# A change to a kernel

A Trainium2 kernel in raw Bass. Each change is traced through the code before it is run; then its result is given, and at the end why.

## The inputs

From the reference program:

~~~python
D_MODEL = 1024
BATCH = 1
SEQ = 512
DEPTH = 2
DEC_BATCH = 8
DEC_SEQ = 4
PAST_LEN = 4096
PAGE_SIZE = 128
HG_HEADS = 4
HG_DK = 128
HG_DV = 128
GLA_HEADS = 4
GLA_DK = 64
GLA_DV = 128
GLA_RANK = 16
GLA_GATE_NORM = 16.0
ML_HEADS = 4
ML_DK = 128
ML_DV = 128
N_BRANCH = 3
BRANCH_W = 512
D_FF = 2816
CHUNK = 64
EPS = 1e-6
NEG_BIG = -1e30
_SPLIT_SIZES = (
    HG_HEADS * HG_DK, HG_HEADS * HG_DK, HG_HEADS * HG_DV, HG_HEADS * HG_DV,
    GLA_HEADS * GLA_DK, GLA_HEADS * GLA_DK, GLA_HEADS * GLA_DV, GLA_HEADS * GLA_DV,
    GLA_RANK,
    ML_HEADS * ML_DK, ML_HEADS * ML_DK, ML_HEADS * ML_DV, ML_HEADS * ML_DV,
    ML_HEADS, ML_HEADS,
    N_BRANCH * D_MODEL,
)
D_IN = int(sum(_SPLIT_SIZES))
_SPLIT_IDX = [int(v) for v in np.cumsum(_SPLIT_SIZES)[:-1]]
kernel_name = "hybrid_hgrn2_gla_mlstm_macaron_step"
_drawn_inputs = setup_inputs
def setup_inputs(seed: int = 0) -> dict:
    key = jax.random.key(seed)
    ks = jax.random.split(key, 32)
    nrm = lambda k, shape, scale: jax.random.normal(k, shape, jnp.float32) * scale
    gain = lambda k, shape: 1.0 + nrm(k, shape, 0.02)
    hd = (DEPTH, DEC_BATCH)
    return {
        "x_prompt": nrm(ks[0], (BATCH, SEQ, D_MODEL), 1.0),
        "x_sample": nrm(ks[1], (DEC_BATCH, DEC_SEQ, D_MODEL), 1.0),
        "state_hgrn": nrm(ks[2], hd + (HG_HEADS, HG_DK, HG_DV), 0.5),
        "state_gla": nrm(ks[3], hd + (GLA_HEADS, GLA_DK, GLA_DV), 1.0),
        "state_mlstm_C": nrm(ks[4], hd + (ML_HEADS, ML_DK, ML_DV), 0.5),
        "state_mlstm_n": nrm(ks[5], hd + (ML_HEADS, ML_DK), 0.5),
        "state_mlstm_m": nrm(ks[6], hd + (ML_HEADS,), 1.0),
        "ffn1_norm": gain(ks[7], (DEPTH, D_MODEL)),
        "ffn1_w_up": nrm(ks[8], (DEPTH, D_MODEL, 2 * D_FF), D_MODEL ** -0.5),
        "ffn1_w_down": nrm(ks[9], (DEPTH, D_FF, D_MODEL), D_FF ** -0.5),
        "mix_norm": gain(ks[10], (DEPTH, D_MODEL)),
        "w_in": nrm(ks[11], (DEPTH, D_MODEL, D_IN), D_MODEL ** -0.5),
        "hgrn_lb_raw": nrm(ks[12], (DEPTH, HG_HEADS * HG_DK), 0.1),
        "hgrn_out_norm": gain(ks[13], (DEPTH, HG_DV)),
        "gla_w_gate_lr": nrm(ks[14], (DEPTH, GLA_RANK, GLA_HEADS * GLA_DK), GLA_RANK ** -0.5),
        "gla_b_gate": nrm(ks[15], (DEPTH, GLA_HEADS * GLA_DK), 0.1),
        "gla_out_norm": gain(ks[16], (DEPTH, GLA_DV)),
        "mlstm_b_i": nrm(ks[17], (DEPTH, ML_HEADS), 0.1),
        "mlstm_b_f": jnp.linspace(3.0, 6.0, ML_HEADS, dtype=jnp.float32)[None, :] + nrm(ks[18], (DEPTH, ML_HEADS), 0.1),
        "mlstm_out_norm": gain(ks[19], (DEPTH, ML_DV)),
        "w_branch": nrm(ks[20], (DEPTH, N_BRANCH, BRANCH_W, D_MODEL), BRANCH_W ** -0.5),
        "w_out": nrm(ks[21], (DEPTH, D_MODEL, D_MODEL), D_MODEL ** -0.5),
        "ffn2_norm": gain(ks[22], (DEPTH, D_MODEL)),
        "ffn2_w_up": nrm(ks[23], (DEPTH, D_MODEL, 2 * D_FF), D_MODEL ** -0.5),
        "ffn2_w_down": nrm(ks[24], (DEPTH, D_FF, D_MODEL), D_FF ** -0.5),
        "final_norm": gain(ks[25], (D_MODEL,)),
    }
def setup_inputs(seed=0):
    import zlib
    import numpy as np
    out = dict(_drawn_inputs(seed))
    spreads = {}
    factors = {'ffn1_norm': 2.777,
     'hgrn_out_norm': 17.89,
     'gla_out_norm': 20.216,
     'mlstm_out_norm': 23.489,
     'ffn2_norm': 5.245,
     'final_norm': 7.84}
    for name, (base, spread) in spreads.items():
        noise = np.random.default_rng([zlib.crc32(name.encode()), seed]).standard_normal(out[name].shape)
        drawn = base * np.exp(spread * noise) if base else spread * noise
        out[name] = jnp.asarray(drawn.astype(out[name].dtype))
    for name, factor in factors.items():
        out[name] = (out[name] * factor).astype(out[name].dtype)
    return out
~~~

## The kernel

This version passes the check below. Parts that the changes do not touch are left out, as marked.

~~~python
import itertools
import numpy as np
from contextlib import ExitStack
import concourse.bass as bass
from concourse import mybir
F32, F32R, U8 = mybir.dt.float32, mybir.dt.float32r, mybir.dt.uint8
ALU = mybir.AluOpType
ACT = mybir.ActivationFunctionType
P = 128
D_MODEL, D_FF, DEPTH = 1024, 2816, 2
SEQ, DEC_B, DEC_T = 512, 8, 4
SMP = DEC_B * DEC_T
TOK = SEQ + SMP
HALF = TOK // 2
KT = D_MODEL // P
HEADS, CH = 4, 128
NCH = SEQ // CH
LEVELS = 7
S_LEVELS = 2
EPS = 1e-6
ROOT_EPS = 1e-3 * (P // 32) ** 0.5
TINY = 1e-36
HUGE = 1e37
FF_BLOCK = 8
FF_TILES = D_FF // P
FF_LAST = FF_TILES - 2 * FF_BLOCK
FFN_PIECES = 2 * FF_TILES + 3 * KT
FAST = FF_TILES // 2 - 1
FFN_TILES = FFN_PIECES - 2 * FAST
UP_AT = (2, 18, 34)
DOWN_AT = (10, 26, 40)
FAST_AT = (-1, 3, 7)
A11, S2, S1, A12, S3, S4, A22 = range(7)
HQ, SMALL, HI, HF, HG, GQ, GK, GG, GV = 0, 4, 5, 9, 13, 17, 19, 21, 25
MIX_TILES = 102
MIX_PIECES = 90
MIX_T0 = MIX_P0 = FFN_TILES
FFN2_T0, FFN2_P0 = MIX_T0 + MIX_TILES, MIX_P0 + MIX_PIECES
TILES, STREAM = FFN2_T0 + FFN_TILES, FFN2_P0 + FFN_TILES
MIX_D0 = FFN_PIECES
FFN2_D0 = MIX_D0 + MIX_PIECES
PIECES = FFN2_D0 + FFN_PIECES
G0, G1, B2, WO = 29, 61, 85, 93
ONE = 1
RING = 2
RAW = 2
assert TILES % 2 == 0 and STREAM % 2 == 0 and RING == RAW == 2
PG = {"next ffn1": 0, "mix": 8, "ffn2": 16}
P_HN, P_BG, P_BI, P_BF, P_LR = 24, 27, 29, 30, 31
NPAR = P_LR + 256
C_ID, C_DIAG, C_NEG = 0, 128, 256
C_NEGS = C_NEG + 128
C_SEL = C_NEGS + 32
C_BM = C_SEL + 512
NCONST = C_BM + 8
def scan_steps(br):
    if br < 2:
        s = [(("v", br, 0), 4), (("v", br, 1), 3), (("d", br, 0), 3), (("d", br, 1), 5)]
        s += [(("lv", br, l), 7) for l in range(1, LEVELS + 1)]
        s += [(("k", br, 0), 3), (("k", br, 1), 1), (("u", br, 0), 7)]
    else:
        s = [(("v", br, 0), 4), (("v", br, 1), 3)] + [(("a", br, h), 6) for h in range(HEADS)]
        s += [(("k", br, 0), 7), (("k", br, 1), 2), (("u", br, 0), 7), (("un", br, 0), 5), (("ns", br, 0), 1), (("den", br, 0), 5)]
    for h in range(HEADS):
        s += [(("o", br, h), 4), (("z", br, h), 8)]
    return s
def weave(tiles, steps, keep=2):
    out, n, spent = [], 0, 0
    parts = []
# ... lines 70 to 79 left out
def mixer_tiles():
    part1 = [("w", i) for i in range(37)]
    part2 = []
    for q in range(4):
        part2 += [("b", 0, 2 * q), ("b", 0, 2 * q + 1), ("ml", 4 + q)]
    part2 += [("ml", u) for u in (*range(0, 4), *range(8, 16))]
    part3 = [("g", 1, m) for m in range(KT)]
    part3 += [("b", 1, m) for m in range(4)] + [("g", 2, 0), ("b", 1, 4), ("b", 1, 5), ("g", 2, 1), ("b", 1, 6),
                                               ("b", 1, 7)] + [("g", 2, m) for m in range(2, KT)]
    part4 = [("b", 2, m) for m in range(KT)] + [("wo", m) for m in range(KT)]
    return part1 + part2 + part3 + part4
TILE_LIST = mixer_tiles()
TILE_AT = {x: t for t, x in enumerate(TILE_LIST)}
ML_AT = {t: x[1] for t, x in enumerate(TILE_LIST) if x[0] == "ml"}
GATE_AT = {G0 + m: (0, m) for m in range(KT)}
GATE_AT.update({t: x[1:] for t, x in enumerate(TILE_LIST) if x[0] == "g"})
GATE_TILE = {x: t for t, x in GATE_AT.items()}
def first_use(x):
    return x[0] != "b" or x[2] % 2 == 0 or x[1:] == (2, KT - 1)
PIECE_AT = list(itertools.accumulate(int(first_use(x)) for x in TILE_LIST))
PIECE_AT = [n - 1 for n in PIECE_AT]
# ... lines 101 to 119 left out
DRAM_AT = {p: dram_of(x) for p, x in zip(PIECE_AT, TILE_LIST)}
def mixer_order():
    def group(t0, t1):
        out = []
        for t in range(t0, t1):
            x = TILE_LIST[t]
            out.append(("branch",) + x[1:] if x[0] == "b" else ("tile", t, 0))
        return out
# ... lines 128 to 135 left out
ORDER = mixer_order()
ONE_SIDED = ("tile", "part", "branch", "out", "stab", "exps")
STEP_NO = {s: i for i, s in enumerate([s for s in ORDER if s[0] not in ONE_SIDED])}
NSTEPS = len(STEP_NO)
assert PIECE_AT[-1] == MIX_PIECES - 1 and len(TILE_LIST) == MIX_TILES - 1
class Chain:
    def __init__(self, eng, sem):
        self.eng, self.sem, self.base, self.n = eng, sem, ONE, 0
    def did(self, ins):
        ins.then_inc(self.sem, 1)
        self.n += 1
    def sync(self):
        self.eng.wait_ge(self.sem, self.base + self.n)
    def link(self, ins):
        self.did(ins)
        self.sync()
    def loop(self, reg, per):
        outer = Chain(self.eng, self.sem)
        outer.base, outer.n = self.base, self.n
        self.base, self.n = self.base + self.n + reg * per, 0
        return outer
    def end(self, outer, per, times):
        self.sync()
        assert self.n <= per, self.n
        if self.n < per:
            self.eng.sem_inc(self.sem, per - self.n)
        self.base, self.n = outer.base, outer.n + per * times
def build(nc, wst, xT, par_d, lb_d, const_d, lvm_d, fg_d, st_h, st_g, st_c, st_n, st_m,
          yT, p_h, p_g, p_c, p_n, s_h, s_g, s_c, s_n, s_m, x_keep):
    ctx = ExitStack()
    with ctx:
        top = [(nc.sbuf_base + 31) // 32 * 32]
        def sb(name, shape, dt=F32, at=None):
            size = 1 if dt == U8 else 4
            for d in shape[1:]:
                size *= d
            if at is None:
                at = top[0]
                top[0] += (size + 31) // 32 * 32
            return nc.alloc_sbuf_tensor_at(name, shape, dt, offset=at), at
# ... lines 176 to 218 left out
        vts, vts_at = sb("vts", [2 * SMP, 4, P])
        kts, _ = sb("kts", [2 * SMP, 4, P])
        sst = [sb("sst0", [P, DEC_B, P])[0], sb("sst1", [P, DEC_B, P], at=tmp_at)[0]]
        rows, _ = sb("rows", [P, 6, TOK], at=gates_at)
        glr, _ = sb("glr", [16, TOK], at=gates_at + 6 * TOK * 4)
        oh = [sb("ohA", [P, 4, TOK], F32R, a_at)[0], sb("ohB", [P, 4, TOK], F32R, b_at)[0]]
        olo = [sb("olA", [P, 4, TOK], F32R, a_at + 8 * TOK * 4)[0], sb("olB", [P, 4, TOK], F32R, b_at + 8 * TOK * 4)[0]]
        Ah, f1 = sb("Ah", [P, FF_BLOCK, TOK], F32R, arena)
        Al, f2 = sb("Al", [P, FF_BLOCK, TOK], F32R, arena + FF_BLOCK * TOK * 4)
        Mh, _ = sb("Mh", [P, KT, TOK], F32R, b_at)
        Ml, _ = sb("Ml", [P, KT, TOK], F32R, b_at + KT * TOK * 4)
        pair, _ = sb("pair", [P, 4, 512], at=vts_at)
        Sh, _ = sb("Sh", [P, 7, 512], F32R, kbuf_at)
        Sl, _ = sb("Sl", [P, 7, 512], F32R, kbuf_at + 7 * 512 * 4)
        wsum, _ = sb("wsum", [P, 3, 512], at=kbuf_at + 14 * 512 * 4)
        assert gates_at + KT * TOK * 4 == kbuf_at + 17 * 512 * 4
        hx_at = X_at + KT * TOK * 4
        Th = [sb("ThM", [P, 4, 4, HALF], F32R, b_at)[0], sb("ThH", [P, 4, 4, HALF], F32R, hx_at)[0]]
        Tl = [sb("TlM", [P, 4, 4, HALF], F32R, b_at + KT * TOK * 4)[0],
              sb("TlH", [P, 4, 4, HALF], F32R, hx_at + KT * TOK * 4)[0]]
        tx = [sb("tx0", [P, 4, TOK], at=f1 + 4 * TOK * 4)[0], sb("tx1", [P, 4, TOK], at=f2 + 4 * TOK * 4)[0]]
        SETS = [setA, setB, setA]
        R0 = [s[:, 0:4, :] for s in SETS]
        R1 = [s[:, 4:8, :] for s in SETS]
        R2 = [s[:, 8:12, :] for s in SETS]
        R3 = [s[:, 12:16, :] for s in SETS]
        KB = [kbuf[:, :, :], R1[1][:, 2:4, :], R1[2]]
        KTOK = [R1[0], R1[1][:, 0:2, :], kbuf[:, :, :]]
        OB = [R1[0], kbuf[:, :, :], kbuf[:, :, :]]
        OH = [oh[0], oh[1], oh[0]]
        OL = [olo[0], olo[1], olo[0]]
        dps = [ctx.enter_context(nc.psum_tensor(f"dense{i}", [P, 2, 512], F32)) for i in range(2)]
        SA = ctx.enter_context(nc.psum_tensor("SA", [P, 2, 512], F32))
        SB = ctx.enter_context(nc.psum_tensor("SB", [P, 2, 512], F32))
        def sem(name):
            return ctx.enter_context(nc.semaphore(name))
        raw_in = [sem(f"raw_in{i}") for i in range(RAW)]
        raw_free = sem("raw_free")
        w_ready = sem("w_ready")
        w_used = sem("w_used")
        tile_done = sem("tile_done")
        slot_free = [sem(f"slot_free{i}") for i in range(2)]
        consts_in = sem("consts_in")
        par_in = sem("par_in")
        x_in = [sem(f"x_in{i}") for i in range(4)]
        silu_done, ffn_gate = sem("silu_done"), sem("ffn_gate")
        wn_in, mix_clear = sem("wn_in"), sem("mix_clear")
        t_ab, t_sum, t_hi, t_lo = sem("t_ab"), sem("t_sum"), sem("t_hi"), sem("t_lo")
        pair_began = sem("pair_began")
        pair_in, w_sum, q_hi, q_lo = sem("pair_in"), sem("w_sum"), sem("q_hi"), sem("q_lo")
        q_lo_pool = sem("q_lo_pool")
        prod_done, prod_copy, prod_read, pair_mid = (sem("prod_done"), sem("prod_copy"), sem("prod_read"),
                                                     sem("pair_mid"))
        dlink, alink, glink = sem("dlink"), sem("alink"), sem("glink")
        const_ready = sem("const_ready")
        ssq_ready, rms_sum, rs_ready = sem("ssq_ready"), sem("rms_sum"), sem("rs_ready")
        norm_h, norm_hi, norm_lo = sem("norm_h"), sem("norm_hi"), sem("norm_lo")
        pre_hi, pre_lo, hq_mul = sem("pre_hi"), sem("pre_lo"), sem("hq_mul")
        ffn_hi, ffn_lo = sem("ffn_hi"), sem("ffn_lo")
        sig_done = sem("sig_done")
        x_store = sem("x_store")
        la_1, la_2, la_3 = sem("la_1"), sem("la_2"), sem("la_3")
        lr_used = sem("lr_used")
        pe_step, dve_step, act_step = sem("pe_step"), sem("dve_step"), sem("act_step")
        step_began = sem("step_began")
        split_began = sem("split_began")
        dve_began = sem("dve_began")
        row_x = sem("row_x")
        row_y = sem("row_y")
# ... lines 288 to 305 left out
        def mask(l):
            return lvm[:, (l - 1) * P:l * P]
        def halves(ap):
            return ap.rearrange("p (a b) -> p a b", a=2)
        def f32(ap):
            return ap.bitcast(F32)
        def kt(br, h):
            return h // 2 if br == 1 else h
        def st_no(br, h):
            return h if br == 0 else 4 + h // 2 if br == 1 else 6 + h
        block = ctx.enter_context(nc.Block())
        @block.sync
        def _(sp):
            sp.sem_inc(raw_free, RAW)
            def load(p, source, j, cols=1024):
                sp.wait_ge(raw_free, p + 1)
                sp.dma_start(raw[:, j, 0:cols], wst[source, :, 0:cols]).then_inc(raw_in[j], 16)
            def load_two(p, source, cols=1024):
                for j in range(2):
                    load(p + j, source + j, j, cols)
            def load_pair(n, source):
                sp.wait_ge(q_lo, ONE + n * 4)
                sp.sem_inc(pair_began, 1)
                sp.wait_ge(q_lo_pool, ONE + n * 3)
                for t in range(2):
                    sp.dma_start(pair[:, 2 * t:2 * t + 2, :].rearrange("p a c -> p (a c)"),
                                 wst[source + t, :, :]).then_inc(pair_in, 16)
            with sp.Fori(0, DEPTH) as L:
                def ffn(p0, d0, which):
                    for b, nf in enumerate((FF_BLOCK, FF_BLOCK, FF_LAST)):
                        off = b * 24
                        if b == 0:
                            load_two(L * STREAM + p0, L * PIECES + d0)
                            load_two(L * STREAM + (p0 + 2), L * PIECES + (d0 + 2))
                            if which:
                                sp.wait_ge(mix_clear, L + 1)
                                sp.sem_inc(pair_began, 1)
                        with sp.Fori(1 if b == 0 else 0, nf // 2) as i:
                            load_two(L * STREAM + (p0 + UP_AT[b]) + i * 2, L * PIECES + (d0 + off) + i * 4)
                            load_pair(L * (2 * FAST) + (which * FAST + FAST_AT[b]) + i,
                                      L * PIECES + (d0 + off + 2) + i * 4)
                        with sp.Fori(0, KT // 2) as i:
                            load_two(L * STREAM + (p0 + DOWN_AT[b]) + i * 2, L * PIECES + (d0 + off + 2 * nf) + i * 2,
                                     nf * P)
# ... lines 350 to 354 left out
        def _(pool):
            pool.sem_inc(w_used, RING - 1)
            pool.sem_inc(q_lo_pool, ONE)
            def split(p, pair, j, cols):
                pool.wait_ge(raw_in[j], pair * 16 + 16)
                pool.wait_ge(w_used, p + 1)
                pool.sem_inc(split_began, 1)
                for q in range(2):
                    cs = slice(q * 512, min((q + 1) * 512, cols))
                    pool.tensor_scalar(Wh[:, j, cs], raw[:, j, cs], 1.0, 0.0, ALU.mult, ALU.add).then_inc(glink, 1)
                    pool.wait_ge(glink, p * 4 + (2 * q + 1))
                    pool.tensor_tensor(Wl[:, j, cs], raw[:, j, cs], f32(Wh[:, j, cs]), ALU.subtract).then_inc(glink, 1)
                    pool.wait_ge(glink, p * 4 + (2 * q + 2))
                    pool.sem_inc(w_ready, 1)
                pool.sem_inc(raw_free, 1)
            with pool.Fori(0, DEPTH) as L:
                def run(p0, p1, cols=1024):
                    with pool.Fori(0, (p1 - p0) // 2) as it:
                        for j in range(2):
                            split(L * STREAM + (p0 + j) + it * 2, L * (STREAM // 2) + p0 // 2 + it, j, cols)
                def ffn(p0, which):
                    for b, nf in enumerate((FF_BLOCK, FF_BLOCK, FF_LAST)):
                        if b == 0:
                            run(p0, p0 + 4)
                        with pool.Fori(1 if b == 0 else 0, nf // 2) as i:
                            for j in range(2):
                                split(L * STREAM + (p0 + UP_AT[b] + j) + i * 2,
                                      L * (STREAM // 2) + (p0 + UP_AT[b]) // 2 + i, j, 1024)
                            n = L * (2 * FAST) + (which * FAST + FAST_AT[b]) + i
                            for q, src in ((S3, pair[:, 2, :]), (S4, wsum[:, 2, :]), (A22, pair[:, 3, :])):
                                pool.wait_ge(q_hi, n * 7 + (q + 1))
                                pool.tensor_tensor(Sl[:, q, :], src, f32(Sh[:, q, :]),
                                                   ALU.subtract).then_inc(q_lo_pool, 1)
                        run(p0 + DOWN_AT[b], p0 + DOWN_AT[b] + KT, nf * P)
                ffn(0, 0)
# ... lines 390 to 392 left out
        def _(pe):
            def dense(p, t, ring, slot, use, hi, lo, k0, nk, first=None, part=None, opens=None, last=1):
                if part != 1:
                    pe.wait_ge(slot_free[slot], ONE + use)
# ... lines 397 to 412 left out
            def rms(n):
                pe.wait_ge(ssq_ready, n + 1)
                for a in range(2):
                    mm = pe.matmul(SB[:, a, 0:HALF], ones[:, :], tmp[:, 3, a * HALF:(a + 1) * HALF],
                                   start=True, stop=True)
                mm.then_inc(rms_sum, 1)
            def ffn(L, t0, p0, norm_no, which):
                hi, lo = ((Hh, Hl), (Mh, Ml))[which]
                def up(t, i, first=None, part=None):
                    dense(L * STREAM + (p0 + t) + i * 2, L * TILES + (t0 + t) + i * 2, t % RING, t % 2,
                          L * (TILES // 2) + (t0 + t) // 2 + i, hi, lo, 0, KT, first, part)
                def fast(n):
                    pe.wait_ge(t_lo, L * 8 + (which * 4 + 4))
                    pe.wait_ge(prod_read, ONE + n * 5)
                    h0, h1 = slice(0, HALF), slice(HALF, TOK)
                    T = [[w[which][:, :, j, :] for j in range(4)] for w in (Th, Tl)]
                    for q, out, opens, copied, read, x in (
                            (A11, SA[:, 0, h0], True, 0, 0, (hi[:, 0:4, h0], lo[:, 0:4, h0])),
                            (S2, SA[:, 1, h0], True, 0, 0, (T[0][1], T[1][1])),
                            (S1, SB[:, 0, h0], True, 0, 0, (T[0][0], T[1][0])),
                            (A12, SA[:, 0, h0], False, 1, 0, (hi[:, 4:8, h0], lo[:, 4:8, h0])),
                            (S3, SA[:, 1, h0], False, 0, 1, (T[0][2], T[1][2])),
                            (S4, SB[:, 0, h0], False, 2, 0, (hi[:, 4:8, h1], lo[:, 4:8, h1])),
                            (A22, SB[:, 1, h0], True, 0, 0, (T[0][3], T[1][3]))):
                        if q < S3:
                            pe.wait_ge(q_lo, ONE + n * 4 + (q + 1))
                        else:
                            pe.wait_ge(q_lo_pool, ONE + n * 3 + (q - S3 + 1))
                        if copied:
                            pe.wait_ge(prod_copy, n * 2 + copied)
                        if read:
                            pe.wait_ge(prod_read, ONE + n * 5 + read)
                        for k in range(4):
                            for m, (w, xs) in enumerate(((Sh, x[0]), (Sh, x[1]), (Sl, x[0]))):
                                mm = pe.matmul(out, w[:, q, k * 128:(k + 1) * 128], xs[:, k, :],
                                               start=(opens and k == 0 and m == 0), stop=(k == 3 and m == 2),
                                               skip_group_check=True)
                        mm.then_inc(prod_done, 1)
                for b, nf in enumerate((FF_BLOCK, FF_BLOCK, FF_LAST)):
                    if b == 0:
                        up(0, 0, (norm_lo, norm_no * KT))
                        up(1, 0, part=0)
                        rms(norm_no)
                        up(1, 0, part=1)
                        up(2, 0)
                        up(3, 0)
                    with pe.Fori(1 if b == 0 else 0, nf // 2) as i:
                        for j in range(2):
                            up(UP_AT[b] + j, i)
                        fast(L * (2 * FAST) + (which * FAST + FAST_AT[b]) + i)
                    hidden = L * (2 * FF_TILES) + (which * FF_TILES + b * FF_BLOCK)
                    with pe.Fori(0, 2) as i:
                        for j in range(4):
                            t = DOWN_AT[b] + j
                            dense(L * STREAM + (p0 + t) + i * 4, L * TILES + (t0 + t) + i * 4, t % RING, t % 2,
                                  L * (TILES // 2) + (t0 + t) // 2 + i * 2, Ah, Al, 0, nf,
                                  (ffn_lo, hidden) if j == 0 else None)
            def tile(L, t, hi, lo, nk=KT, k0=0, first=None, part=None, opens=None, last=1):
                g = MIX_T0 + t
                p = PIECE_AT[t]
                dense(L * STREAM + (MIX_P0 + p), L * TILES + g, (MIX_P0 + p) % RING, g % 2, L * (TILES // 2) + g // 2,
                      hi, lo, k0, nk, first, part, opens, last)
            def sample_products(br):
                for hh in range(HEADS):
                    mm = pe.matmul(SB[0:SMP, 0, hh * SMP:(hh + 1) * SMP], KB[br][:, kt(br, hh), SEQ:TOK],
                                   R0[br][:, hh, SEQ:TOK], start=True, stop=True)
                return mm
            def state_query(L, br, h, out):
                n = st_no(br, h)
                pe.wait_ge(st_in[n % 2], L * 80 + 16 * (n // 2 + 1))
                pe.sem_inc(step_began, 1)
                for b in range(DEC_B):
                    j = b % 4
                    pe.matmul(out[j * SMP:(j + 1) * SMP, :], qm[:, b * SMP:(b + 1) * SMP], sst[n % 2][:, b, :],
                              start=(b < 4), stop=(b > 4), skip_group_check=True)
                return pe.matmul(out[0:SMP, :], att[0:SMP, h, SEQ:TOK], vts[0:SMP, h, :], start=False, stop=True,
                                 skip_group_check=True)
            def both(out, in_, idn):
                tpose(out[0:SMP, :], in_, idn)
                return pe.matmul(out[SMP:2 * SMP, :], in_, idn, start=True, stop=True)
            def tpose(out, in_, idn):
                return pe.transpose(out, in_, idn)
            def step(L, s):
# ... lines 496 to 501 left out
                Q, K, V = R0[br], KB[br], R2[br]
# ... lines 503 to 648 left out
            def sel(q, h):
                return const[32 * q:32 * q + 4, C_SEL + h * 128:C_SEL + (h + 1) * 128]
# ... lines 651 to 678 left out
        def _(act):
            ch = Chain(act, alink)
            LN_EXP = "natural_log_exp_and_others"
# ... lines 682 to 684 left out
            def act_norm(n):
                act.preload_act_table_set(LN_EXP)
                act.wait_ge(rms_sum, n + 1)
                ch.sync()
                ch.link(act.activation(halves(tmp[:, 2, :]), SB[:, :, 0:HALF], ACT.Ln, bias=epsc[:, 0:1],
                                       scale=1.0 / D_MODEL))
                act.activation(tmp[:, 2, :], tmp[:, 2, :], ACT.Exp, scale=-0.5).then_inc(rs_ready, 1)
            def mix_norm(L):
                def hi(k):
                    act.wait_ge(norm_h, L * KT + (k + 1))
                    act.activation(Hh[:, k, :], tmp[:, k % 2, :], ACT.Copy).then_inc(norm_hi, 1)
                def sig(t):
                    if t > 1:
                        act.wait_ge(hq_mul, L * SMALL + (t - 1))
                    act.wait_ge(slot_free[t % 2], ONE + L * (TILES // 2) + ((MIX_T0 + t) // 2 + 1))
                    act.activation(tmp[:, 4 + t % 2, :], R0[0][:, t, :], ACT.Sigmoid).then_inc(sig_done, 1)
# ... lines 701 to 704 left out
            def ffn(L, t0, norm_no, which):
                weights = par[:, PG["ffn2"]:PG["ffn2"] + KT] if which else wn[:, :]
                if not which:
                    act.wait_ge(wn_in, L + 1)
                def scaled(k):
                    if k > 1:
                        act.wait_ge(t_lo, L * 8 + (which * 4 + k - 1))
                    for a, m in enumerate((k, k + 4)):
                        act.activation(tx[k % 2][:, a, :], X[:, m, :], ACT.Copy,
                                       scale=weights[:, m:m + 1]).then_inc(t_ab, 1)
                def combined_hi(k):
                    act.wait_ge(t_sum, L * 32 + (which * 16 + 4 * k + 4))
                    act.activation(Th[which][:, k, :, :].rearrange("p a b -> p (a b)"),
                                   tx[k % 2][:, 2:4, :].rearrange("p a b -> p (a b)"), ACT.Copy).then_inc(t_hi, 1)
                scaled(0)
                scaled(1)
                combined_hi(0)
                combined_hi(1)
                act_norm(norm_no)
                for b, nf in enumerate((FF_BLOCK, FF_BLOCK, FF_LAST)):
                    if b == 0:
                        for j in range(2):
                            use = L * (TILES // 2) + (t0 // 2 + j + 1)
                            act.wait_ge(slot_free[0], ONE + use)
                            act.activation(tmp[:, 4 + j, :], tmp[:, 4 + j, :], ACT.Silu).then_inc(silu_done, 1)
                            act.wait_ge(slot_free[1], ONE + use)
                            act.activation(Ah[:, j:j + 1, :], tmp[:, j:j + 1, :], ACT.Copy).then_inc(ffn_hi, 1)
                            scaled(2 + j)
                            combined_hi(2 + j)
                    with act.Fori(1 if b == 0 else 0, nf // 2) as i:
                        n = L * (2 * FAST) + (which * FAST + FAST_AT[b]) + i
                        for q, src in ((A11, pair[:, 0, :]), (S2, wsum[:, 1, :]), (S1, wsum[:, 0, :]),
                                       (A12, pair[:, 1, :]), (S3, pair[:, 2, :]), (S4, wsum[:, 2, :]),
                                       (A22, pair[:, 3, :])):
                            if q in (A11, A12, A22):
                                act.wait_ge(pair_in, n * 32 + 32)
                            else:
                                act.wait_ge(w_sum, n * 4 + {S1: 1, S2: 2, S3: 3, S4: 4}[q])
                            act.wait_ge(prod_done, n * 7 + (q + 1))
                            act.activation(Sh[:, q, :], src, ACT.Copy).then_inc(q_hi, 1)
                        use = L * (TILES // 2) + (t0 + UP_AT[b]) // 2 + 1 + i
                        act.wait_ge(slot_free[0], ONE + use)
                        act.activation(tmp[:, 4, :], tmp[:, 4, :], ACT.Silu).then_inc(silu_done, 1)
                        act.wait_ge(prod_done, 7 + n * 7 + 1)
                        act.activation(tmp[:, 3, 0:HALF], SA[:, 0, 0:HALF], ACT.Copy).then_inc(prod_copy, 1)
                        act.wait_ge(slot_free[1], ONE + use)
                        act.activation(Ah[:, bass.ds(i * 2, 1), :], tmp[:, 0:1, :], ACT.Copy).then_inc(ffn_hi, 1)
                        act.wait_ge(prod_done, 7 + n * 7 + 3)
                        act.activation(tmp[:, 1, HALF:TOK], SB[:, 0, 0:HALF], ACT.Copy).then_inc(prod_copy, 1)
                        act.wait_ge(prod_read, ONE + n * 5 + 2)
                        act.wait_ge(pair_mid, n * 3 + 2)
                        act.activation(tmp[:, 5, :], tmp[:, 5, :], ACT.Silu).then_inc(silu_done, 1)
                        act.wait_ge(pair_mid, n * 3 + 3)
                        act.activation(Ah[:, bass.ds(i * 2 + 1, 1), :], tmp[:, 1:2, :], ACT.Copy).then_inc(ffn_hi, 1)
                for m in range(KT):
                    use = L * (TILES // 2) + (t0 + DOWN_AT[2] + m) // 2 + 1
                    if which:
                        square_and_hi(Hh, m, 0, m % 2, use, norm_hi)
                    else:
                        square_and_hi(Mh, m, PG["mix"], m % 2, use, pre_hi)
            def square_and_hi(dst, m, g0, slot, use, done):
                def square():
                    act.activation(tmp[:, 4 + m % 2, :], X[:, m, :], ACT.Square).then_inc(sq_in, 1)
                act.wait_ge(slot_free[slot], ONE + use)
                if m == KT - 1:
                    square()
                act.activation(dst[:, m, :], X[:, m, :], ACT.Copy,
                               scale=par[:, g0 + m:g0 + m + 1]).then_inc(done, 1)
                if m < KT - 1:
                    square()
            def tile_wait(L, t):
                act.wait_ge(tile_done, ONE + L * TILES + (MIX_T0 + t + 1))
            def tile(L, t):
                slot = (MIX_T0 + t) % 2
                ps = dps[slot][:, :, 0:HALF]
                free = slot_free[slot]
                if t in range(HG, GQ) or t in range(GG, GV):
# ... lines 782 to 788 left out
                elif t in range(GQ, GK):
                    tile_wait(L, t)
                    for e in range(2):
                        ins = act.activation(halves(R0[1][64 * e:64 * e + 64, 2 * (t - GQ) + e, :]),
                                             dps[slot][64 * e:64 * e + 64, :, 0:HALF], ACT.Copy, scale=0.125)
                        ch.did(ins)
                    ch.sync()
                    act.sem_inc(free, 1)
                elif t in range(HI, HF) or t in range(GK, GG) or t in range(GV, G0) or ML_AT.get(t, 12) < 12:
# ... lines 798 to 805 left out
                    else:
                        u = ML_AT[t]
                        dst = (R0, R1, R2)[u // 4][2][:, u % 4, :]
                        if u // 4 == 1:
                            scale = float(P) ** -0.5
                    act.activation(halves(dst), ps, ACT.Copy, scale=scale).then_inc(free, 1)
                elif t in ML_AT:
                    tile_wait(L, t)
# ... lines 814 to 818 left out
            def dma_state(L, i, store):
                if i < 4:
                    d, v = (s_h, st_h), (lambda a: a[L, :, i, :, :].rearrange("b d v -> d b v"))
                elif i < 6:
                    d, v = (s_g, st_g), (lambda a: a[L, :, i - 4, :, :].rearrange("b d v -> d b v"))
                else:
                    d, v = (s_c, st_c), (lambda a: a[L, :, i - 6, :, :].rearrange("b d v -> d b v"))
                if store:
                    act.dma_start(v(d[0]), sst[i % 2][:, :, :]).then_inc(st_out[i % 2], 16)
                else:
                    act.dma_start(sst[i % 2][:, :, :], v(d[1])).then_inc(st_in[i % 2], 16)
            def exps(L):
                act.wait_ge(row_x, L + 1)
                ch.did(act.activation(wrow[32:36, :], rows[0:4, 1, :], ACT.Exp))
                ch.did(act.activation(wrow[64:68, :], rows[0:4, 3, :], ACT.Exp, scale=-1.0))
                ch.link(act.activation(rows[0:4, 5, :], rows[0:4, 0, :], ACT.Exp))
                act.sem_inc(row_e, 1)
            def step(L, s):
# ... lines 837 to 912 left out
                elif kind == "z":
# ... lines 914 to 920 left out
                    act.wait_ge(h_of, idx + 1)
                    act.activation(OH[br][:, h, :], O[:, h, :], ACT.Copy).then_inc(h_hi, 1)
                    if br != 1 or h % 2 == 1:
                        act.wait_ge(st_upd, idx + 1)
# ... lines 925 to 944 left out
            with act.Fori(0, DEPTH) as L:
# ... lines 946 to 953 left out
                for s in ORDER:
# ... lines 955 to 961 left out
                    elif s[0] == "out":
                        act.dma_start(s_m[L, :, :], mO[:, :]).then_inc(out_sem, 16)
                        act.wait_ge(x_store, L * 16 + 16)
                        for m in range(KT + 1):
                            if m < KT:
                                act.wait_ge(mg_f, (L * KT + m) + 1)
                                act.activation(Hh[:, m, :], X[:, m, :], ACT.Copy).then_inc(mg_hi, 1)
                            if m:
                                act.wait_ge(mg_lo, L * KT + m)
# ... lines 971 to 992 left out
        def _(dve):
# ... lines 994 to 999 left out
            TT, TS, STT = dve.tensor_tensor, dve.tensor_scalar, dve.scalar_tensor_tensor
            def square_sum(n, m):
                ch.sync()
                dve.wait_ge(sq_in, n * KT + (m + 1))
                ch.did(TT(tmp[:, 3, :], tmp[:, 3, :], tmp[:, 4 + m % 2, :], ALU.add))
                if m == KT - 1:
                    ssq_end()
            def ssq_start():
                ch.did(dve.memset(tmp[:, 3, :], 0.0))
            def ssq_end():
                ch.sync()
                dve.sem_inc(ssq_ready, 1)
            def scaled_lo(dst, hi, m, g, n, his=norm_hi, los=norm_lo):
                dve.wait_ge(his, n * KT + (m + 1))
                STT(dst[:, m, :], X[:, m, :], g, f32(hi[:, m, :]), ALU.mult, ALU.subtract).then_inc(los, 1)
            def mix_norm(L):
                n, g0, rs = L * 3 + 1, PG["mix"], tmp[:, 2, :]
                def h(k):
                    if k > 1:
                        dve.wait_ge(norm_lo, n * KT + (k - 1))
                    STT(tmp[:, k % 2, :], X[:, k, :], par[:, g0 + k:g0 + k + 1], rs,
                        ALU.mult, ALU.mult).then_inc(norm_h, 1)
                def lo(k):
                    dve.wait_ge(norm_hi, n * KT + (k + 1))
                    TT(Hl[:, k, :], tmp[:, k % 2, :], f32(Hh[:, k, :]), ALU.subtract).then_inc(norm_lo, 1)
                def hq_scale(t):
                    g = MIX_T0 + t
                    dve.wait_ge(tile_done, ONE + L * TILES + (g + 1))
                    TT(halves(R0[0][:, t, :]), dps[g % 2][:, :, 0:HALF], halves(rs), ALU.mult).then_inc(
                        slot_free[g % 2], 1)
                def hq_gate(t):
                    dve.wait_ge(sig_done, L * 16 + (t + 1))
                    TT(R0[0][:, t, :], R0[0][:, t, :], tmp[:, 4 + t % 2, :], ALU.mult).then_inc(hq_mul, 1)
# ... lines 1033 to 1042 left out
            def ffn(L, t0, norm_no, which):
                rs = halves(tmp[:, 2, :])
                h0, h1 = slice(0, HALF), slice(HALF, TOK)
                def combined(k):
                    base = L * 32 + (which * 16 + 4 * k)
                    A, B, C, D = (tx[k % 2][:, j, :] for j in range(4))
                    dve.wait_ge(t_ab, L * 16 + (which * 8 + 2 * k + 2))
                    TT(C[:, h0], A[:, h1], A[:, h0], ALU.subtract).then_inc(t_sum, 1)
                    dve.wait_ge(t_sum, base + 1)
                    TT(C[:, h1], B[:, h1], C[:, h0], ALU.subtract).then_inc(t_sum, 1)
                    TT(D[:, h0], B[:, h1], A[:, h1], ALU.subtract).then_inc(t_sum, 1)
                    dve.wait_ge(t_sum, base + 2)
                    TT(D[:, h1], C[:, h1], B[:, h0], ALU.subtract).then_inc(t_sum, 1)
                def combined_lo(k):
                    dve.wait_ge(t_hi, L * 8 + (which * 4 + k + 1))
                    TT(Tl[which][:, k, :, :].rearrange("p a b -> p (a b)"),
                       tx[k % 2][:, 2:4, :].rearrange("p a b -> p (a b)"),
                       f32(Th[which][:, k, :, :]).rearrange("p a b -> p (a b)"), ALU.subtract).then_inc(t_lo, 1)
                def gate(f, t, j):
                    dve.wait_ge(tile_done, ONE + L * TILES + (t0 + 1) + t)
                    TT(halves(tmp[:, 4 + j, :]), dps[0][:, :, 0:HALF], rs, ALU.mult).then_inc(slot_free[0], 1)
                    dve.wait_ge(silu_done, f + 1)
                    TT(tmp[:, 4 + j, :], tmp[:, 4 + j, :], tmp[:, 2, :], ALU.mult).then_inc(ffn_gate, 1)
                def value(f, t, j, at):
                    dve.wait_ge(tile_done, ONE + L * TILES + (t0 + 2) + t)
                    dve.wait_ge(ffn_gate, f + 1)
                    TT(halves(tmp[:, j, :]), dps[1][:, :, 0:HALF], halves(tmp[:, 4 + j, :]),
                       ALU.mult).then_inc(slot_free[1], 1)
                    hidden_lo(f, j, at)
                def hidden_lo(f, j, at):
                    dve.wait_ge(ffn_hi, f + 1)
                    TT(Al[:, at, :], tmp[:, j:j + 1, :], f32(Ah[:, at, :]), ALU.subtract).then_inc(ffn_lo, 1)
                def weights(n):
                    dve.wait_ge(pair_in, n * 32 + 32)
                    dve.sem_inc(dve_began, 1)
                    dve.wait_ge(q_lo_pool, ONE + n * 3)
                    TT(wsum[:, 0, :], pair[:, 2, :], pair[:, 3, :], ALU.add).then_inc(w_sum, 1)
                    dve.wait_ge(w_sum, n * 4 + 1)
                    TT(wsum[:, 1, :], wsum[:, 0, :], pair[:, 0, :], ALU.subtract).then_inc(w_sum, 1)
                    TT(pair[:, 2, :], pair[:, 0, :], pair[:, 2, :], ALU.subtract).then_inc(w_sum, 1)
                    dve.wait_ge(w_sum, n * 4 + 2)
                    TT(wsum[:, 2, :], pair[:, 1, :], wsum[:, 1, :], ALU.subtract).then_inc(w_sum, 1)
                    for q, src in ((A11, pair[:, 0, :]), (S2, wsum[:, 1, :]), (S1, wsum[:, 0, :]),
                                   (A12, pair[:, 1, :])):
                        dve.wait_ge(q_hi, n * 7 + (q + 1))
                        TT(Sl[:, q, :], src, f32(Sh[:, q, :]), ALU.subtract).then_inc(q_lo, 1)
                def product(n, k):
                    dve.wait_ge(prod_done, 7 + n * 7 + k)
                combined(0)
                combined(1)
                combined_lo(0)
                combined_lo(1)
                dve.wait_ge(rs_ready, norm_no + 1)
                dve.sem_inc(dve_began, 1)
                for b, nf in enumerate((FF_BLOCK, FF_BLOCK, FF_LAST)):
                    f0 = L * (2 * FF_TILES) + (which * FF_TILES + b * FF_BLOCK)
                    if b == 0:
                        for j in range(2):
                            gate(f0 + j, 2 * j, j)
                            value(f0 + j, 2 * j, j, slice(j, j + 1))
                            combined(2 + j)
                            combined_lo(2 + j)
                    with dve.Fori(1 if b == 0 else 0, nf // 2) as i:
# ... lines 1106 to 1127 left out
                        dve.wait_ge(pair_mid, n * 3 + 1)
                        TT(tmp[:, 1, h0], tmp[:, 1, h0], SB[:, 1, h0], ALU.subtract).then_inc(prod_read, 1)
                        dve.wait_ge(prod_read, ONE + n * 5 + 5)
                        dve.wait_ge(ffn_gate, f + 2)
                        TT(tmp[:, 1, :], tmp[:, 1, :], tmp[:, 5, :], ALU.mult).then_inc(pair_mid, 1)
                        hidden_lo(f + 1, 1, bass.ds(i * 2 + 1, 1))
                    if b < 2:
                        with dve.Fori(0, 2) as i:
                            for j in range(4):
                                dve.wait_ge(tile_done, ONE + L * TILES + (t0 + DOWN_AT[b] + j + 1) + i * 4)
                                xs = X[:, bass.ds(i * 4 + j, 1), :].rearrange("p a (b c) -> p (a b) c", b=2)
                                STT(xs, dps[j % 2][:, :, 0:HALF], 0.5, xs, ALU.mult,
                                    ALU.add).then_inc(slot_free[j % 2], 1)
                ssq_start()
                for m in range(KT):
                    t = t0 + DOWN_AT[2] + m
                    dve.wait_ge(tile_done, ONE + L * TILES + (t + 1))
                    STT(halves(X[:, m, :]), dps[m % 2][:, :, 0:HALF], 0.5, halves(X[:, m, :]), ALU.mult,
                        ALU.add).then_inc(slot_free[m % 2], 1)
                    dve.wait_ge(slot_free[m % 2], ONE + L * (TILES // 2) + (t // 2 + 1))
# ... lines 1148 to 1155 left out
            def tile(L, t):
                g = MIX_T0 + t
                slot = g % 2
                ps = dps[slot][:, :, 0:HALF]
                free = slot_free[slot]
                silu_no = ([*range(HQ, SMALL), *range(HF, HG), *range(HG, GQ), *range(GG, GV)])
# ... lines 1162 to 1172 left out
                elif t == SMALL:
# ... lines 1174 to 1179 left out
                    dve.sem_inc(lr_used, 2)
            def tree(ap, op, width, levels, first=1):
                for l in range(first, levels + 1):
                    bs, hf = 1 << l, 1 << (l - 1)
                    v = ap[:, 0:width].rearrange("p (n b) -> p n b", b=bs)
                    ch.link(TT(v[:, :, hf:bs], v[:, :, hf:bs],
                               v[:, :, hf - 1:hf].to_broadcast([HEADS, width // bs, hf]), op))
# ... lines 1187 to 1239 left out
            def qkt_update(br, l):
                w = TOK if l <= S_LEVELS else SEQ
                bs, hf = 1 << l, 1 << (l - 1)
                def bl(ap):
                    return ap[:, :, 0:w].rearrange("p h (n b) -> p h n b", b=bs)
                T = R1[br] if br == 0 else R1[1][:, 0:2, :]
# ... lines 1246 to 1258 left out
            def own_queries(br, h):
                ch.did(dve.tensor_copy(qm[:, :].rearrange("p (b t) -> p b t", b=DEC_B)[:, :, 0:DEC_T],
                                       R0[br][:, h, SEQ:TOK].rearrange("p (b t) -> p b t", t=DEC_T)))
            def step(L, s):
# ... lines 1263 to 1293 left out
                elif kind == "lv":
# ... lines 1295 to 1315 left out
                    if h == LEVELS:
                        T = R1[br][:, 0:nt, :]
# ... lines 1318 to 1347 left out
                elif kind == "un":
                    U = SA[:, 0, 0:16].rearrange("p (h c) -> p h c", c=4)
# ... lines 1350 to 1377 left out
                elif kind == "z":
# ... lines 1379 to 1390 left out
                    dve.wait_ge(h_hi, idx + 1)
                    TT(OL[br][:, h, :], O[:, h, :], f32(OH[br][:, h, :]), ALU.subtract).then_inc(h_lo, 1)
                    dve.wait_ge(h_lo, idx + 1)
                ch.sync()
# ... lines 1395 to 1417 left out
            def merged_lo(L, m):
                dve.wait_ge(mg_hi, (L * KT + m) + 1)
                TT(Hl[:, m, :], X[:, m, :], f32(Hh[:, m, :]), ALU.subtract).then_inc(mg_lo, 1)
            ch.did(dve.memset(ones[:, :], 1.0))
            ch.did(dve.memset(epsc[:, 0:1], EPS))
# ... lines 1423 to 1499 left out
def _tiles(w):
    return w.reshape(w.shape[0] // P, P, w.shape[1] // P, P).transpose(0, 2, 1, 3)
# ... lines 1502 to 1505 left out
        def put(tiles, at=0):
            nonlocal n
            out[l, n, :, at:at + tiles.shape[0], :] = tiles.transpose(1, 0, 2)
        def ffn(up, down):
            nonlocal n
            up, down = _tiles(up), _tiles(down)
            for f0, nf in ((0, FF_BLOCK), (FF_BLOCK, FF_BLOCK), (2 * FF_BLOCK, FF_LAST)):
                for f in range(f0, f0 + nf):
                    put(up[:, f]); n += 1
                    put(up[:, FF_TILES + f]); n += 1
                for m in range(KT):
                    put(down[f0:f0 + nf, m]); n += 1
# ... lines 1518 to 1524 left out
        def proj(x):
            nonlocal n
            for i in range(x.shape[1] // P):
                put(_tiles(x)[:, i]); n += 1
        def gate(b):
            proj(part[15][:, b * D_MODEL:(b + 1) * D_MODEL])
        def branch(b):
            nonlocal n
            t = _tiles(a["w_branch"][l, b])
            for m in range(0, KT, 2):
                put(t[:, m]); put(t[:, m + 1], 4); n += 1
# ... lines 1536 to 1566 left out
def kernel(**inputs):
# ... lines 1568 to 1570 left out
    def cols(v, n):
        return v.reshape(DEPTH, n, P).transpose(2, 0, 1)
# ... lines 1573 to 1599 left out
    args = [nc.dram_tensor(k, v.shape, mybir.dt.from_np(v.dtype), kind="ExternalInput").ap() for k, v in arrays.items()]
# ... lines 1601 to 1606 left out
    args += [nc.dram_tensor(k, s, F32, kind="ExternalOutput").ap() for k, s in outs.items()]
    args.append(nc.dram_tensor("x_keep", (P, KT, TOK), F32, kind="Internal").ap())
# ... lines 1609 to 1618 left out
~~~

## The check

Each version is built for the chip and then run in the instruction-level simulator with its race detector on. The run must end, and the outputs must be finite and agree with the reference within bounds. A version can fail by a data race, a semaphore race, a deadlock, NaN or inf, wrong values, a read of memory that it has not written, or a refusal by the build. The simulator fills memory that was never written with NaN and refuses most reads of bytes that still belong to an earlier tile. The race detector takes semaphore waits and drains, with what follows from them, as order. Queue order serves between TensorE's matmuls and transposes, except in the row-tile case below; on another engine it does not order a compute instruction's write after an earlier compute instruction's read, whatever the distance. It also counts as data races, when nothing orders them, two engines on one PSUM bank and 32-partition quadrant, reads included; two matmuls from different row tiles of one tiling mode into one bank and quadrant; and two Pool instructions in which different Q7 cores both read or both write the same 16 partitions, the cores being counted from each operand's start partition. A wait on an engine's compute instruction covers its earlier compute instructions. Most reads of SBUF or PSUM bytes last written under another tensor's name are refused, padding included.

## Change 1, to the kernel above

~~~diff
--- before.py
+++ after.py
@@ -231,6 +231,8 @@
         Sh, _ = sb("Sh", [P, 7, 512], F32R, kbuf_at)
         Sl, _ = sb("Sl", [P, 7, 512], F32R, kbuf_at + 7 * 512 * 4)
         wsum, _ = sb("wsum", [P, 3, 512], at=kbuf_at + 14 * 512 * 4)
+        def blocks(ap):
+            return ap.rearrange("p (a b) -> p a b", b=P)
         assert gates_at + KT * TOK * 4 == kbuf_at + 17 * 512 * 4
         hx_at = X_at + KT * TOK * 4
         Th = [sb("ThM", [P, 4, 4, HALF], F32R, b_at)[0], sb("ThH", [P, 4, 4, HALF], F32R, hx_at)[0]]
@@ -247,9 +249,11 @@
         OB = [R1[0], kbuf[:, :, :], kbuf[:, :, :]]
         OH = [oh[0], oh[1], oh[0]]
         OL = [olo[0], olo[1], olo[0]]
-        dps = [ctx.enter_context(nc.psum_tensor(f"dense{i}", [P, 2, 512], F32)) for i in range(2)]
-        SA = ctx.enter_context(nc.psum_tensor("SA", [P, 2, 512], F32))
-        SB = ctx.enter_context(nc.psum_tensor("SB", [P, 2, 512], F32))
+        dense_banks = ctx.enter_context(nc.psum_tensor("dense", [P, 4, 512], F32))
+        step_banks = ctx.enter_context(nc.psum_tensor("steps", [P, 4, 512], F32))
+        dps = [dense_banks[:, 2 * i:2 * i + 2, :] for i in range(2)]
+        SA, SB = step_banks[:, 0:2, :], step_banks[:, 2:4, :]
+        WS = [dense_banks[:, :, HALF:HALF + P], step_banks[:, :, HALF:HALF + P]]
         def sem(name):
             return ctx.enter_context(nc.semaphore(name))
         raw_in = [sem(f"raw_in{i}") for i in range(RAW)]
@@ -733,15 +737,15 @@
                             combined_hi(2 + j)
                     with act.Fori(1 if b == 0 else 0, nf // 2) as i:
                         n = L * (2 * FAST) + (which * FAST + FAST_AT[b]) + i
-                        for q, src in ((A11, pair[:, 0, :]), (S2, wsum[:, 1, :]), (S1, wsum[:, 0, :]),
-                                       (A12, pair[:, 1, :]), (S3, pair[:, 2, :]), (S4, wsum[:, 2, :]),
-                                       (A22, pair[:, 3, :])):
+                        for q, src in ((A11, blocks(pair[:, 0, :])), (S2, WS[1]), (S1, WS[0]),
+                                       (A12, blocks(pair[:, 1, :])), (S3, blocks(pair[:, 2, :])),
+                                       (S4, blocks(wsum[:, 2, :])), (A22, blocks(pair[:, 3, :]))):
                             if q in (A11, A12, A22):
                                 act.wait_ge(pair_in, n * 32 + 32)
                             else:
                                 act.wait_ge(w_sum, n * 4 + {S1: 1, S2: 2, S3: 3, S4: 4}[q])
                             act.wait_ge(prod_done, n * 7 + (q + 1))
-                            act.activation(Sh[:, q, :], src, ACT.Copy).then_inc(q_hi, 1)
+                            act.activation(blocks(Sh[:, q, :]), src, ACT.Copy).then_inc(q_hi, 1)
                         use = L * (TILES // 2) + (t0 + UP_AT[b]) // 2 + 1 + i
                         act.wait_ge(slot_free[0], ONE + use)
                         act.activation(tmp[:, 4, :], tmp[:, 4, :], ACT.Silu).then_inc(silu_done, 1)
@@ -1076,16 +1080,16 @@
                     dve.wait_ge(pair_in, n * 32 + 32)
                     dve.sem_inc(dve_began, 1)
                     dve.wait_ge(q_lo_pool, ONE + n * 3)
-                    TT(wsum[:, 0, :], pair[:, 2, :], pair[:, 3, :], ALU.add).then_inc(w_sum, 1)
+                    a11, a12, a21, a22 = (blocks(pair[:, j, :]) for j in range(4))
+                    TT(WS[0], a21, a22, ALU.add).then_inc(w_sum, 1)
                     dve.wait_ge(w_sum, n * 4 + 1)
-                    TT(wsum[:, 1, :], wsum[:, 0, :], pair[:, 0, :], ALU.subtract).then_inc(w_sum, 1)
+                    TT(WS[1], WS[0], a11, ALU.subtract).then_inc(w_sum, 1)
                     TT(pair[:, 2, :], pair[:, 0, :], pair[:, 2, :], ALU.subtract).then_inc(w_sum, 1)
                     dve.wait_ge(w_sum, n * 4 + 2)
-                    TT(wsum[:, 2, :], pair[:, 1, :], wsum[:, 1, :], ALU.subtract).then_inc(w_sum, 1)
-                    for q, src in ((A11, pair[:, 0, :]), (S2, wsum[:, 1, :]), (S1, wsum[:, 0, :]),
-                                   (A12, pair[:, 1, :])):
+                    TT(blocks(wsum[:, 2, :]), a12, WS[1], ALU.subtract).then_inc(w_sum, 1)
+                    for q, src in ((A11, a11), (S2, WS[1]), (S1, WS[0]), (A12, a12)):
                         dve.wait_ge(q_hi, n * 7 + (q + 1))
-                        TT(Sl[:, q, :], src, f32(Sh[:, q, :]), ALU.subtract).then_inc(q_lo, 1)
+                        TT(blocks(Sl[:, q, :]), src, f32(blocks(Sh[:, q, :])), ALU.subtract).then_inc(q_lo, 1)
                 def product(n, k):
                     dve.wait_ge(prod_done, 7 + n * 7 + k)
                 combined(0)
~~~

### Trace

**Step 1. The hunks.**
- Hunk 1 adds `blocks(ap)`, which views 512 columns as `[P, 4, 128]`.
- Hunk 2 replaces four 2-bank PSUM tensors with two 4-bank ones. `dps[0]` is dense banks 0-1 and `dps[1]` dense banks 2-3. `SA` is step banks 0-1 and `SB` step banks 2-3. `WS[0]` and `WS[1]` are columns 272:400 of all four banks of the dense and the step tensor.
- Hunk 3 (ScalarE) makes the S2 and S1 sources `WS[1]` and `WS[0]`, and writes `Sh` through `blocks`. Its waits on `w_sum`, `pair_in` and `prod_done` are unchanged.
- Hunk 4 (VectorE, `weights`) makes the first two sums write `WS[0]` and `WS[1]`. The third sum and the two `Sl` subtractions read them. `w_sum`, `q_hi` and `q_lo` keep their counts.

**Step 2. Do space and shapes hold?**
HALF is (512+32)/2 = 272, so columns 272 to 399 lie inside a 512-column bank. Four blocks of 128 give 512 elements, which matches `blocks(pair[:, j, :])`. Each new tensor takes 4 x 2 KiB per partition, 16 KiB in all. That is the whole of PSUM, and the four 4 KiB tensors took the same. SBUF does not grow. `dps`, `SA` and `SB` are now slices, and indexing such as `dps[slot][:, :, 0:HALF]` applies to a slice as well. Shapes and space are sound.

**Step 3. Are the operands legal?**
The Trainium skill's page "PSUM — Partial Sum Buffer" allows a VectorE instruction only one tensor input from PSUM, and 4-byte writes.
- `TT(WS[0], a21, a22, ALU.add)` has none.
- `TT(WS[1], WS[0], a11, ALU.subtract)` has one.
- `TT(blocks(wsum[:, 2, :]), a12, WS[1], ALU.subtract)` has one.
- The `Sl` subtractions pair `WS` with an SBUF `Sh`.

All `WS` operands are fp32. GpSimd reads `pair[:, 2, :]`, `wsum[:, 2, :]` and `pair[:, 3, :]`, all still in SBUF. No operand breaks a rule.

**Step 4. Who writes the moved bytes before they are read?**
`WS[0]` is written first and raises `w_sum` to n*4+1. VectorE waits for that before it reads `WS[0]`. `WS[1]` raises it to n*4+2. ScalarE waits n*4+2 for S2 and n*4+1 for S1, so both values exist by then. `wsum[:, 2, :]` is still written before `w_sum` n*4+4. Never-written data is ruled out by these waits.

**Step 5. Can matmul flags damage the sums?**
A matmul with start set clears written bits, not data, and in the FFN its output covers columns 0:272 at most. Data in columns 272:400 survives. VectorE writes change no bits, so later products start as before. Values are safe; bank sharing is a separate question.

**Step 6. Do ScalarE and VectorE meet on the step banks?**
Take n = 0. VectorE issues:
1. the `WS[0]` add, `w_sum` = 1, then its wait for 1;
2. the `WS[1]` subtract, `w_sum` = 2;
3. the `pair[:, 2, :]` subtract, `w_sum` = 3;
4. `dve.wait_ge(w_sum, n * 4 + 2)`, which passes at 2;
5. `TT(blocks(wsum[:, 2, :]), a12, WS[1], ...)`, which reads all four step banks on all 128 partitions and gives `w_sum` = 4.

ScalarE at S2 executes `act.wait_ge(w_sum, n * 4 + 2)` and `act.wait_ge(prod_done, n * 7 + 2)`. The second is met by the previous products. It then executes `act.activation(blocks(Sh[:, q, :]), src, ACT.Copy)` with `src = WS[1]`, reading the same four banks.

Does anything order instruction 5 against that copy? The copy's wait is satisfied by instruction 2, before instruction 5. VectorE's first `q_hi` wait stands after instruction 5, so it does not hold instruction 5 behind the copy. ScalarE does not wait for `w_sum` n*4+4 until S4. The two reads are unordered on the same bank and quadrant.

The cited page states that reads against reads also raise PSUM_COLLISION, and the check counts reads too. With `wsum` in SBUF, two reads of one row were harmless, and that is why the wait at 2 sufficed. The same holds at a middle n and at the last, since every count moves by 4 and 7 per trip.

**Step 7. Is there a second pair on the dense banks between the two readers?**
VectorE's `TT(WS[1], WS[0], a11)` reads dense banks before `w_sum` = 2. ScalarE reads `WS[0]` for S1 only after its S2 copy, which waited for 2, so that pair is ordered. VectorE's S2 `Sl` subtraction reads step banks while ScalarE's S1 copy reads dense banks, which are different. VectorE's S1 `Sl` subtraction waits `q_hi` n*7+3, after the S1 copy. These accesses close.

**Step 8. Does TensorE meet `WS[0]`?**
In each trip TensorE issues `up(UP_AT[b] + j, i)` for j = 0 and 1, then `fast(n)`. The up tiles write `dps[0]` and `dps[1]`, dense banks 0-3. The printed wait in `dense` is `pe.wait_ge(slot_free[slot], ONE + use)`, and GpSimd's two weight splits come ahead of its own `q_hi` waits in the trip. The first printed waits on `q_lo` stand in `fast`, after the up tiles.

On VectorE, `weights(n)` waits before its first write for `pair_in` and `q_lo_pool` only, neither of which depends on this trip's up tiles. In the trip ScalarE performs its seven copies before the Silu, so VectorE's sums must precede the gate's Silu result. A matmul into dense banks while VectorE writes `WS[0]` therefore looks open. The call site of `weights` in the loop and the rest of `dense` are left out, so this pair is probable rather than proven.

**Step 9. Do old products in `SA` and `SB` meet `WS[1]`?**
`fast(n)` begins with A11 after `q_lo` ONE + n*4 + 1, which follows all four sums on VectorE. Yet ScalarE's S2 and S1 copies and VectorE's later `Sl` reads continue after that first `q_lo`. A11 writes `SA[:, 0, h0]`, step bank 0, as soon as `q_lo` reaches ONE + n*4 + 1. VectorE's S2 `Sl` subtraction then reads `WS[1]`, including step bank 0, and raises only the second `q_lo`. Nothing printed holds the A11 matmuls back from that read. This is another TensorE-against-VectorE conflict on one bank.

**Step 10. Could the run stop before this?**
No semaphore count changed and no wait was added or removed, so no deadlock comes from the diff. Build refusal was not supported by steps 2 and 3.

**Step 11. Weighing.**
The pairs in steps 6 and 9 rest on printed lines and occur in the first fast pair. Step 8 adds a likely third. The forecast is an unordered PSUM bank access, reported by the race detector before any value is compared.

Verdict before the run: it fails with a data race (chance of passing: 3 in 100).

### Result

The version failed with a data race.

~~~text
PsumBankConflict: PSUM bank conflict (core 0): DVE WRITE(dense) and the earlier PE WRITE(dense) both use PSUM bank 0, partitions 0-31, and nothing orders them: the earlier instruction is PE instruction #241 and engine DVE is only synchronized with PE instructions through #194.
Prior Instruction I-3443 :  PE Matmult out=[dt.float32@dense_set:[[2048, 128], [1, 272]]] in=[dt.float32r@Hh_50_set+3808:[[4352, 128], [1, 272]], dt.float32r@Wl_54_set+896:[[2048, 128], [1, 128]]] start_tensor_calc=False stop_tensor_calc=True tile_size=(128, 128) tile_position=(0, 0) 
Current Instruction I-16691 : DVE TensorTensor wait:S[q_lo_pool]>=R[DVE_tmp_16688] out=[dt.float32@dense_set+272:[[2048, 128], [512, 4], [1, 128]]] in=[dt.float32@pair_105_set+1024:[[2048, 128], [1, 512]], dt.float32@pair_105_set+1536:[[2048, 128], [1, 512]]] op=AluOpType.add  update:S[w_sum]++1
~~~

## Trying a fix

Step 8 found it: PE #241 is the trip's first up tile, writing bank 0, while DVE, synchronized only through #194, issues the `WS[0]` add. PE must wait for `WS`'s last read before those tiles, which closes step 9 too; step 6 needs S2's copy to wait for the fourth `w_sum`.

~~~diff
--- before.py
+++ after.py
@@ -462,7 +462,9 @@
                         up(3, 0)
                     with pe.Fori(1 if b == 0 else 0, nf // 2) as i:
+                        n = L * (2 * FAST) + (which * FAST + FAST_AT[b]) + i
+                        pe.wait_ge(q_lo, ONE + n * 4 + 3)
                         for j in range(2):
                             up(UP_AT[b] + j, i)
-                        fast(L * (2 * FAST) + (which * FAST + FAST_AT[b]) + i)
+                        fast(n)
                     hidden = L * (2 * FF_TILES) + (which * FF_TILES + b * FF_BLOCK)
                     with pe.Fori(0, 2) as i:
@@ -744,5 +746,5 @@
                                 act.wait_ge(pair_in, n * 32 + 32)
                             else:
-                                act.wait_ge(w_sum, n * 4 + {S1: 1, S2: 2, S3: 3, S4: 4}[q])
+                                act.wait_ge(w_sum, n * 4 + {S1: 1, S2: 4, S3: 3, S4: 4}[q])
                             act.wait_ge(prod_done, n * 7 + (q + 1))
                             act.activation(blocks(Sh[:, q, :]), src, ACT.Copy).then_inc(q_hi, 1)
~~~

The third `q_lo` follows ScalarE's S1 copy and VectorE's last `WS` read, so up tiles and products come after both. S2's copy now follows VectorE's third sum. The new risk is a deadlock, but the sums, the first three copies and `pair_in` need only earlier tiles and products. Left-out lines likely wait for all seven old products before the next `weights`. No count or space changes, so a pass is likely. Chance of passing: 86 in 100.

The patched version passed the check.

The pass confirms that with the two added orders the reported conflict is gone, no other is reported and no deadlock arises; the patched version was not run on a chip. The patch cures the fault and keeps both sums in PSUM. It gives up the overlap of a trip's up tiles with these sums and their copies, and of S2's copy with the last sum. No run tested either wait alone. The forecast guessed at the left-out product waits.

## Why change 1 failed

The deciding rule is the check's, and the PSUM page of the Trainium skill agrees: accesses by two engines conflict by bank and 32-partition quadrant, so disjoint columns do not exempt them. Before the change `wsum` was in SBUF, and `weights` touched no PSUM and needed no order against the up tiles.

A chip would be harmed if the two overlap: the page reports PSUM_COLLISION for TensorE and VectorE writes at disjoint columns (one host), with the VectorE write mostly dropped.

The trace in hindsight. Step 11 ranked step 8 behind steps 6 and 9 as "a likely third", yet its pair begins with the first `WS` instruction of the trip and was reported first. Step 8 rested partly on the left-out call of `weights` and the rest of `dense`; the result settles that doubt. The pairs of steps 6 and 9 follow from printed waits, step 9's provided that the left-out rest of `dense` adds no order, but no run reported them, since the failing run stopped earlier. Step 6 errs in one detail: at n = 0 no earlier products exist, so the wait on `prod_done` is met by a start count, which the `7 +` in `product` implies and whose increment is left out; its pair stands. The patched version orders all three: the up tiles and A11 come after the last use of `WS`, and S2's copy comes after VectorE's sum into `wsum[:, 2, :]`.

To carry over. When scratch data moves from SBUF into spare PSUM columns, list every TensorE, ScalarE and VectorE access to each bank and 32-partition quadrant its pattern crosses, and find the waits that order every two accesses from different engines there; disjoint columns and reads do not exempt them.
